# Transformer layer: three kinds of attention, then a convolved gated feed-forward

A Trainium2 kernel in Tile, and a series of changes to it. Each change is traced through the code, then its result is given.

The kernel normalises the input, projects it with split hi/lo `F32R` operands (`mm3`), and runs three kinds of attention: `fox` heads with forget gates, latent heads, and sliding-window heads. Dense heads run as units, where `unit` issues `dense_A` of one unit and then `dense_B` of the unit before it, and `run_fill` puts projection steps between them. The up and down projections use seven-product block forms (`up_pair`, `dn_chunk`) with a convolution and a gelu gate between them, and the down projection ends in plain groups. Most SBUF tiles come from one pool with the tags `s` (41 slots), `p` (6) and `pt` (2), and the PSUM tags `mm`, `tp` and `sc` have two slots each. Tracked tile accesses order the engines, and the feed-forward items are sorted by time and issued under `manual_schedule`, where each engine that it lists keeps the order of the list.

## The inputs

The reference program's inputs, by name, type and shape:

~~~text
x: float32 [1, 1024, 1024]
attn_pre_norm: float32 [1, 1024]
w_in: float32 [1, 1024, 1956]
forget_bias: float32 [1, 4]
swa_sinks: float32 [1, 8]
rel_bias: float32 [32, 8]
q_latent_norm: float32 [1, 256]
w_uq: float32 [1, 256, 384]
kv_latent_norm: float32 [1, 128]
w_ukv: float32 [1, 128, 512]
group_norm: float32 [1, 1024]
w_out: float32 [1, 1024, 1024]
attn_post_norm: float32 [1, 1024]
ffn_pre_norm: float32 [1, 1024]
w_up: float32 [1, 1024, 5632]
conv_w: float32 [1, 3, 5632]
conv_b: float32 [1, 5632]
w_down: float32 [1, 2816, 1024]
ffn_post_norm: float32 [1, 1024]
~~~

## The kernel

This version passes the check below. Parts that the changes do not touch are left out, as marked.

~~~python
from contextlib import ExitStack
import numpy as np
import concourse.bass as bass
import concourse.tile as tile
from concourse import mybir
from concourse._compat import with_exitstack
F32 = mybir.dt.float32
F32R = mybir.dt.float32r
BF16 = mybir.dt.bfloat16
AF = mybir.ActivationFunctionType
ALU = mybir.AluOpType
AX = mybir.AxisListType
PSUM = bass.MemoryType.PSUM
DRAM = bass.MemoryType.DRAM
P = 128
SEQ = 1024
D = 1024
NT = SEQ // P
NK = D // P
DFF = 2816
NC2 = DFF // P
EPS = 1e-6
NEG = -1e30
FORDER = ("K1a K1b Q1a Q1b rope CAa CAb CKa CKb Csq CBa CBb Qsq Css Crb k0 k1 Qss v0 v1 v2 v3 KAa Qrb KAb q0 q1 q2 q3 "
          "VAa VAb A2a SV A1a A1b A0a A0b A3a A3b MB A2b")
NFILL = (1, 3, 5)
RH = (1.002, 1.147, 1.241, 1.2, 1.96, 0.699)
PH = (1, 2, 2, 0, 1, 2)
LD, SP = 4, 2
SLOTS = 41
TAGS = {"tpd": "tp", "tps": "tp", "accd": "mm", "accs": "mm", "tpo": "sc", "tpo2": "tp", "tph": "tp", "pso": "mm",
        "psl": "tp", "bps": "tp", "psct": "mm", "psmk": "mm", "psmv": "tp", "psmq": "mm", "tpv": "tp", "bps2": "tp",
        "tpk": "tp"}
ENG = {"cth": "V", "ctl": "G", "uph": "V", "upl": "V", "dnh": "A", "dnl": "G", "tgh": "V", "tgl": "V", "woh": "A",
# ... lines 35 to 37 left out
NF = 6
NL = 8
CHUNKS = (2, 3, 3)
NS = sum(CHUNKS)
GROUPS = ((16, 17, 18), (19, 20, 21))
PRE = (0, NC2, 1, NC2 + 1, 2, NC2 + 2)[:NF]
NP = NF // 2
PB = 6
ABS = {"PN": -3.91, "U0": -3.427, "keys": -7.788, "w0": -4.979, "U1": -3.23, "w1": -3.623, "U2": -2.305,
# ... lines 47 to 51 left out
REL = {"Q": -0.965, "A0": 0.595, "A1": 0.092, "M10": 2.221, "B0": 1.243, "M11": 0.739, "O1": 2.446, "B1": 1.525,
       "M20": 2.627, "M21": 1.902, "O0": 2.761, "P": 3.706, "X": 1.747}
@with_exitstack
def trunk_kernel(ctx: ExitStack, tc: tile.TileContext, a: dict, out: bass.AP):
    nc = tc.nc
    V, A, G, T = nc.vector, nc.scalar, nc.gpsimd, nc.tensor
    cst = ctx.enter_context(tc.tile_pool(name="cst", bufs=1))
    slots = ctx.enter_context(tc.tile_pool(name="slots", bufs=SLOTS))
    small = ctx.enter_context(tc.tile_pool(name="small", bufs=6))
    dram = ctx.enter_context(tc.tile_pool(name="dram", bufs=1, space=DRAM))
    ps2 = ctx.enter_context(tc.tile_pool(name="ps2", bufs=2, space=PSUM))
    ps1 = ctx.enter_context(tc.tile_pool(name="ps1", bufs=2, space=PSUM))
    def E(k):
        return {"A": A, "V": V, "G": G}[ENG[k]]
    def scale_by(dst, src, s, eng):
        if eng is A:
            A.mul(dst, src, s)
        else:
            eng.tensor_scalar(out=dst, in0=src, scalar1=s, scalar2=None, op0=ALU.mult)
    def S(name, dt=F32, shape=(P, 1024), tag="s", bufs=None):
        return slots.tile(list(shape), dt, tag=tag, name=name, bufs=bufs)
    def sm(name, w, dt=F32):
        return small.tile([P, w], dt, tag=f"sm{w}", name=name)
    def bank(name, tag="mm", shape=(P, 512)):
        tag = TAGS.get(name, tag)
        return (ps2 if tag == "sc" else ps1).tile(list(shape), F32, tag=tag, name=name)
    def banks(name, shape=(P, 1024)):
        return ps2.tile(list(shape), F32, tag="sc", name=name)
    def load(dst, src):
        dst = dst.bitcast(F32) if dst.dtype == F32R else dst
        src = src.bitcast(F32) if src.dtype == F32R else src
        nc.sync.dma_start(out=dst, in_=src)
    def const(name, shape, src, dt=F32):
        t = cst.tile(list(shape), dt, name=name)
        load(t, src)
        return t
    def blk(i, n=P):
        return slice(i * n, (i + 1) * n)
    def rstd(dst, ssq, n):
        w = ssq.shape[-1]
        v = sm("var", w)
        V.tensor_scalar(out=v, in0=ssq, scalar1=1.0 / n, scalar2=EPS, op0=ALU.mult, op1=ALU.add)
        G.tensor_tensor(out=dst, in0=v, in1=mhalf[:, 0:w], op=ALU.pow)
    def square_sum(dst, src):
        for c in range(dst.shape[-1]):
            s = src[:, blk(c, 512)] if dst.shape[-1] > 1 else src
            j = small.tile([P, 512], BF16, tag="junk", name="junk", bufs=1)
            A.activation(j[:, 0:s.shape[-1]], s, AF.Square, accum_out=dst[:, c:c + 1])
    def square_sum2(dst, src):
        n = len(src)
        h = sm("sq2", 2 * n)
        for j in range(n):
            square_sum(h[:, 2 * j:2 * j + 2], src[j])
        h = h.rearrange("p (n two) -> p n two", two=2)
        V.tensor_tensor(out=dst, in0=h[:, :, 0], in1=h[:, :, 1], op=ALU.add)
    def copy_hi(dst, src, eng):
        if eng is V:
            V.tensor_copy(dst, src)
        else:
            A.copy(dst, src)
    def sub(dst, x, hi, eng=None):
        (eng or G).tensor_tensor(out=dst, in0=x, in1=hi.bitcast(F32), op=ALU.subtract)
    def mm3(ps, lh, ll, rh, rl, start, stop):
        T.matmul(ps, lhsT=lh, rhs=rh, start=start, stop=False)
        T.matmul(ps, lhsT=lh, rhs=rl, start=False, stop=False)
        T.matmul(ps, lhsT=ll, rhs=rh, start=False, stop=stop)
    KF0, QF0, CKV, CQ, KF1, QF1, KA, VA, QA = 0, 1, 2, 3, 5, 6, 7, 8, 9
    TG = 292
# ... lines 120 to 122 left out
    for i in (KF0, QF0):
        wkeys.append((("ct", i), a["wqk"][i], 1024))
    for j in range(4):
        wkeys.append((("tg", j), a["wtg"][j], 2 * TG))
    forder = FORDER.split()
    for s in forder:
        if s[:2] in ctile and s[2] == "a":
            wkeys.append((("ct", ctile[s[:2]]), a["wqk"][ctile[s[:2]]], 1024))
        elif s == "k0":
            wkeys.append((("ukv", 0), a["w_ukv"], 512))
        elif s == "q0":
            wkeys.append((("uq", 0), a["w_uq"], 1024))
    for k in (4, 5, 6, 7, 0, 1, 2, 3):
        wkeys.append((("wo", k), a["w_out"][k], 1024))
    for i in PRE:
        wkeys.append((("up", i), a["w_up"][i], 1024))
    windex = {k[0]: j for j, k in enumerate(wkeys)}
    wraw, wsp = {}, {}
# ... lines 141 to 158 left out
    def W(key, ld=LD, sp=SP):
        j = windex[key]
        w_ahead(j + ld, j + sp)
        return wsp[key]
    pp = const("pp", [P, 27], a["pp"])
    g_pre, g_ql, g_kvl, g_grp, g_ffn = (pp[:, 0:8], pp[:, 8:10], pp[:, 10:11], pp[:, 11:19], pp[:, 19:27])
    mhalf = cst.tile([P, 8], F32, name="mhalf")
    V.memset(mhalf, -0.5)
    warm = cst.tile([P, 8], F32, name="warm")
    A.copy(warm, mhalf)
    ones = cst.tile([P, P], F32, name="ones")
    V.memset(ones, 1.0)
    rst = cst.tile([P, NT], F32, name="rst")
    den = cst.tile([P, NT, 16], F32, name="den")
    ident = cst.tile([P, P], F32, name="ident")
    hTh = [S(f"hTh{k}", F32R) for k in range(NK)]
    hTl = [S(f"hTl{k}", F32R) for k in range(NK)]
    R = S("R")
    def xT_load(c, k, n):
        raw = S("xTraw", F32, (P, 2, 512))
        load(raw[:, 0:n], a["xT"][:, k:k + n, blk(c, 512)])
        return [raw[:, j] for j in range(n)]
    def xT_split(c, k, raw):
        cs = blk(c, 512)
        A.activation(hTh[k][:, cs], raw, AF.Identity, scale=g_pre[:, k:k + 1])
        V.scalar_tensor_tensor(out=hTl[k][:, cs], in0=raw, scalar=g_pre[:, k:k + 1], in1=hTh[k][:, cs].bitcast(F32),
                               op0=ALU.mult, op1=ALU.subtract)
    def x_load(c):
        xts = [S("xt") for tt in range(4)]
        for tt in range(4):
            load(xts[tt], a["x"][blk(4 * c + tt), :])
        return xts
    def row_stats(c, xts):
        ssq = sm("ssq4", 4)
        square_sum2(ssq, xts)
        rstd(rst[:, 4 * c:4 * c + 4], ssq, D)
    def row_bcast(c):
        A.copy(R[:, blk(c, 512)], along_free(rst[:, 4 * c:4 * c + 4]))
    def along_free(r):
        ps = bank("bps", "tp")
        for tt in range(4):
            dg = small.tile([P, P], F32, tag="dg", name="dg", bufs=2)
            V.tensor_scalar(out=dg, in0=ident, scalar1=r[:, tt:tt + 1], scalar2=None, op0=ALU.mult)
            T.matmul(ps[:, blk(tt)], lhsT=ones, rhs=dg, start=True, stop=True)
        return ps
    def ct_mm(ps, i, c):
        wh, wl = W(("ct", i))
        cs = blk(c, 512)
        for k in range(NK):
            mm3(ps, wh[:, blk(k)], wl[:, blk(k)], hTh[k][:, cs], hTl[k][:, cs], k == 0, k == NK - 1)
    ctmp = {}
    def ct_evac(ps, i, c):
        if c == 0:
            ctmp[i] = S(f"ct{i}")
        if i in (QF0, QF1) or i >= QA:
            V.scalar_tensor_tensor(out=ctmp[i][:, blk(c, 512)], in0=ps, scalar=0.125, in1=R[:, blk(c, 512)],
                                   op0=ALU.mult, op1=ALU.mult)
        else:
            V.tensor_tensor(out=ctmp[i][:, blk(c, 512)], in0=ps, in1=R[:, blk(c, 512)], op=ALU.mult)
        if c == 1 and i not in (VA, CKV, CQ, CQ + 1):
            load(cd[i], ctmp[i])
    cd = dram.tile([13, P, SEQ], F32, name="cd")
    vfd = dram.tile([NT, P, 256], F32, name="vfd")
    mvd = dram.tile([NT, P, 256], F32, name="mvd")
    mqd = dram.tile([4, P, SEQ], F32, name="mqd")
    mkd = dram.tile([2, P, SEQ], F32, name="mkd")
    krd = dram.tile([64, SEQ], F32, name="krd")
    fqd = dram.tile([4, 4, SEQ], F32, name="fqd")
    fkd = dram.tile([4, 4, SEQ], F32, name="fkd")
    bd0 = dram.tile([8, 384], F32, name="bd0")
    bd = dram.tile([P, 8 * 384], F32, name="bd")
    x2d = dram.tile([SEQ, D], F32, name="x2d")
    gd = dram.tile([NC2, P, SEQ], F32, name="gd")
    def step(f, *x):
        return lambda: f(*x)
    w0 = [(S("wraw"), S("wh", F32R), S("wl", F32R)) for j in range(2)]
    for j in range(2):
        wsp[wkeys[j][0]] = w0[j][1:]
    wpos[0] = wpos[1] = 2
    def w0_load(j, c):
        load(w0[j][0][:, blk(c, 512)], wkeys[j][1][:, blk(c, 512)])
    def w0_split(j, c):
        raw, hi, lo = [w[:, blk(c, 512)] for w in w0[j]]
        copy_hi(hi, raw, V)
        sub(lo, raw, hi)
# ... lines 244 to 251 left out
    vecs = cst.tile([P, 12], F32, name="vecs")
# ... lines 253 to 272 left out
    def tg_mm(ps, t):
        w = [W(("tg", j), 1, 1) for j in range(4)]
        for k in range(NK):
            wh, wl = w[k // 2]
            cs = blk(k % 2, TG)
            mm3(ps[:, 0:TG], hTh[k][:, blk(t)], hTl[k][:, blk(t)], wh[:, cs], wl[:, cs], k == 0, k == NK - 1)
    Z = cst.tile([P, 4, NT], F32, name="Z")
    kr = S("kr", F32, (P, NT, 32))
    def tg1(t):
        ps = bank("pstg")
        tg_mm(ps, t)
        vt = S("vt")
        A.mul(vt[:, 0:TG], ps[:, 0:TG], rst[:, t:t + 1])
        G.tensor_copy(kr[:, t, :], vt[:, 260:292])
        V.tensor_tensor(out=Z[:, :, t], in0=vt[:, 256:260], in1=fb, op=ALU.add)
        load(vfd[t], vt[:, 0:256])
# ... lines 289 to 304 left out
    def bias_line():
# ... lines 306 to 316 left out
        for j in range(4):
            t = S("bl", F32, (P, 768), tag="p", bufs=PB)
            load(t, flat[:, blk(j, 768)].broadcast_to([P, 768]))
            load(bd[:, blk(j, 768)], t)
# ... lines 321 to 323 left out
    nsink = cst.tile([P, 8], F32, name="nsink")
# ... lines 325 to 329 left out
    def forget():
# ... lines 331 to 335 left out
        lf = sm("flf", 32)
        V.scalar_tensor_tensor(out=lf, in0=z, scalar=0.0, in1=e, op0=ALU.min, op1=ALU.subtract)
        pf = sm("fpf", 32)
        lf3 = lf.rearrange("p (h t) -> p h t", t=NT)
# ... lines 340 to 354 left out
    def rope_k():
# ... lines 356 to 359 left out
        d = S("krdup", F32, (P, NT, P))
        tmp = S("krt")
        t1, t2 = kr[:, :, 0:16], kr[:, :, 16:32]
        u = [tmp[:, blk(j)].rearrange("p (t j) -> p t j", t=NT) for j in range(4)]
        for o_, x_, y_ in ((u[0], t1, cos), (u[1], t2, sin), (u[2], t1, sin), (u[3], t2, cos)):
            V.tensor_tensor(out=o_, in0=x_, in1=y_, op=ALU.mult)
        for b in (0, 32):
            V.tensor_tensor(out=d[:, :, b:b + 16], in0=u[0], in1=u[1], op=ALU.subtract)
            V.tensor_tensor(out=d[:, :, b + 16:b + 32], in0=u[2], in1=u[3], op=ALU.add)
        kt = S("krT")
# ... lines 370 to 376 left out
    rlat = cst.tile([P, 2, NT], F32, name="rlat")
    rbl = {}
    def lat_split(j, c):
        cs = blk(c, 512)
        if c == 0:
            lat[j] = (S("lath", F32R), S("latl", F32R))
        g = g_kvl if j == CKV else g_ql[:, j - CQ:j - CQ + 1]
        A.activation(lat[j][0][:, cs], ctmp[j][:, cs], AF.Identity, scale=g)
        V.scalar_tensor_tensor(out=lat[j][1][:, cs], in0=ctmp[j][:, cs], scalar=g, in1=lat[j][0][:, cs].bitcast(F32),
                               op0=ALU.mult, op1=ALU.subtract)
    def lat_sq(js):
        sq = [S("lsq") for j in js]
        for y, j in enumerate(js):
            A.activation(sq[y], ctmp[j], AF.Square)
        if len(js) == 2:
            G.tensor_tensor(out=sq[0], in0=sq[0], in1=sq[1], op=ALU.add)
        lat["sq", js[0]] = sq[0]
    def lat_ssq(js):
        x = 0 if js[0] == CKV else 1
        sq = lat["sq", js[0]]
        ps = bank("psl", "tp")
        for t in range(NT):
            T.matmul(ps[:, t:t + 1], lhsT=sq[:, blk(t)], rhs=ones[:, 0:1], start=True, stop=True)
        q = sm("lq", 8)
        V.tensor_copy(q, ps[:, 0:NT])
        rstd(rlat[:, x, :], q, 128 * len(js))
# ... lines 403 to 413 left out
    def mla_k(h2):
        wh, wl = W(("ukv", 0))
        kt = S("mkt")
        for c in range(2):
            ps = bank("psmk")
            mm3(ps, wh[:, blk(h2)], wl[:, blk(h2)], lat[CKV][0][:, blk(c, 512)], lat[CKV][1][:, blk(c, 512)], True, True)
            V.tensor_tensor(out=kt[:, blk(c, 512)], in0=ps, in1=rbl[0][:, blk(c, 512)], op=ALU.mult)
        load(mkd[h2], kt)
    def mla_v(t2):
        wh, wl = W(("ukv", 0))
        ps = bank("psmv")
        for j in range(2):
            t = 2 * t2 + j
            mm3(ps[:, blk(j, 256)], lat[CKV][0][:, blk(t)], lat[CKV][1][:, blk(t)], wh[:, 256:512], wl[:, 256:512], True, True)
        vt = S("mvt", F32, (P, 2, 256))
        for j in range(2):
            A.mul(vt[:, j], ps[:, blk(j, 256)], rlat[:, 0, 2 * t2 + j:2 * t2 + j + 1])
        load(mvd[2 * t2:2 * t2 + 2].rearrange("j p c -> p j c"), vt)
# ... lines 432 to 441 left out
    def dup(src, name):
        t = S(name)
        load(t[0:64, :], src)
        load(t[64:128, :], src)
        return t
# ... lines 447 to 450 left out
            vr = S("vr", F32, (P, NT, P))
            load(vr, src[:, :, 64 * h:64 * h + 128].rearrange("t p c -> p t c"))
            for e in range(2):
                v = S("v", F32R, (P, NT, P))
                es = blk(e, 64)
                copy_hi(v[:, :, 0:64], vr[:, :, es], E("vh"))
                sub(v[:, :, 64:128], vr[:, :, es], v[:, :, 0:64], E("vl"))
                vals[key, h + e] = v
        return vals[key, h]
    def fox_prep(h):
        rows = blk(h % 2, 64)
        el = E(f"fl{h}")
        kraw = dup(cd[(KF0, KF1)[h // 2], rows, :], "fkr")
        qraw = dup(cd[(QF0, QF1)[h // 2], rows, :], "fqr")
        kk, kl = S("fk", F32R), S("fkl", F32R)
        copy_hi(kk, kraw, E("fk"))
        sub(kl[0:64, :], kraw[0:64, :], kk[0:64, :], el)
        load(kl[64:68, :], fkd[:, h, :])
        q2, qf = S("fq", F32R), S("fqf", F32R)
        copy_hi(q2, qraw, E("fq"))
        load(qf[0:64, :], q2[0:64, :])
        load(qf[64:68, :], fqd[:, h, :])
        sub(q2[64:128, :], qraw[64:128, :], q2[64:128, :], el)
        heads["f", h] = dict(passes=[(q2, 128, kk), (qf, 68, kl)], v=values("f", h, vfd),
                             k=h // 2, e=h % 2, d=8 + h)
    def mla_prep(h):
        kraw, qraw = S("mkr"), S("mqr")
        load(kraw[0:64, :], mkd[h // 2, blk(h % 2, 64), :])
        load(kraw[64:128, :], krd)
        load(qraw, mqd[h])
        kh, kl = S("mkh", F32R), S("mkl", F32R)
        copy_hi(kh, kraw, E("mk"))
        sub(kl, kraw, kh, E("ml"))
        qh, ql = S("mqh", F32R), S("mql", F32R)
        copy_hi(qh, qraw, E("mq"))
        sub(ql, qraw, qh, E("ml"))
        heads["m", h] = dict(passes=[(qh, 128, kh), (ql, 128, kh), (qh, 128, kl)], v=values("m", h, mvd),
                             k=2 + h // 2, e=h % 2, d=12 + h)
    oBC = {}
    def pt_evac(tp, b0=0):
        pt = S("pt", F32R, (P, 2, 512), tag="pt", bufs=2)
        cs = slice(b0 * P, 4 * P)
        with tc.high_priority(100):
            copy_hi(pt[:, 0, cs], tp[:, b0 * P:], E("pth"))
            sub(pt[:, 1, cs], tp[:, b0 * P:], pt[:, 0, cs], V)
        return pt
    def add_halves(dst, src, e):
        es, xs = blk(e, 64), blk(1 - e, 64)
        t = small.tile([P, 256], F32, tag="ot", name="ot", bufs=2)
        tv = t if len(src.shape) == 2 else t.rearrange("p (a b) -> p a b", b=P)
        copy_hi(tv[es], src[xs], E("ah"))
        V.tensor_tensor(out=dst[es], in0=src[es], in1=tv[es], op=ALU.add)
    def dense_A(hd, pr):
        passes = hd["passes"]
        res = []
        sc = None
        for ii in range(2):
            i = 2 * pr + ii
            n = (i + 1) * P
            off = 0
            if n > 512 or ii == 0:
                sc = banks("scd")
            if n <= 512:
                off = 512 * ii
            elif n == 640:
                off = 128
            c0 = 0
            while c0 < n:
                c1 = min(n, (off + c0) // 512 * 512 + 512 - off)
                for x, (ql, rows, kl) in enumerate(passes):
                    T.matmul(sc[:, off + c0:off + c1], lhsT=ql[0:rows, blk(i)], rhs=kl[0:rows, c0:c1],
                             start=x == 0, stop=x == len(passes) - 1)
                    if c1 == n and x == 0:
                        T.matmul(sc[:, off + n - P:off + n], lhsT=identb, rhs=maskb, start=False, stop=False)
                c0 = c1
            s = sc[:, off:off + n]
            nm = sm("nm", 1)
            with tc.high_priority(100):
                V.tensor_reduce(out=nm, in_=s, axis=AX.X, op=ALU.max, negate=True)
            p = S("pd", tag="p", bufs=PB)
            A.activation(p[:, 0:n], s, AF.Exp, bias=nm, accum_out=den[:, i, hd["d"]:hd["d"] + 1])
            res.append(p)
        return res
    def dense_B(hd, pr, pp_):
        acc = bank("accd")
        for jp in range(pr + 1):
            tp = bank("tpd", "tp")
            d = int(jp == pr)
            for jj in range(2):
                j = 2 * jp + jj
                for ii in range(2):
                    if j <= 2 * pr + ii:
                        T.transpose(tp[:, blk(2 * jj + ii + (d if jj == 0 else 0))], pp_[ii][:, blk(j)], ident)
            pt = pt_evac(tp, d)
            ops = [(2 * jp, slice(d * P, (2 + d) * P), slice(0, 256)), (2 * jp + 1, slice((2 + d) * P, 512), slice(d * P, 256))]
            if d and pr:
# ... lines 547 to 549 left out
            for o, (j, bs, cs) in enumerate(ops):
                for x in range(2):
                    T.matmul(acc[:, cs], lhsT=hd["v"][:, j], rhs=pt[:, x, bs], start=j == 0 and x == 0,
                             stop=d == 1 and x == 1 and (o == len(ops) - 1 or (o == 0 and not pr)))
        if pr not in oBC:
# ... lines 555 to 557 left out
    def make_bias():
        base = bd[0:1, 0:1]
        for g in range(2):
            bias[g] = S(f"bias{g}", F32, (P, 4, 256))
            load(bias[g], bass.AP(tensor=base.tensor, offset=base.offset + 4 * g * 384 + 127,
                                  ap=[[8 * 384 - 1, P], [384, 4], [1, 256]]))
# ... lines 564 to 576 left out
    def swa_keys():
        for g in range(2):
            raw = dup(cd[KA, blk(g, 64), :], "skr")
            kk, kl = S("sk", F32R), S("skl", F32R)
            copy_hi(kk, raw, E("sk"))
            sub(kl[blk(g, 64), :], raw[blk(g, 64), :], kk[blk(g, 64), :], E("skl"))
            V.memset(kl[blk(1 - g, 64), :].bitcast(F32), 0.0)
            swk.append((kk, kl))
    swq = {}
    def swa_q(n):
# ... lines 587 to 596 left out
    def swa_A(n, g):
# ... lines 598 to 602 left out
        for h in range(4):
            T.matmul(sc[:, h, k0:], lhsT=q[:, 4 * g + h], rhs=kk[:, ks], start=True, stop=False)
            T.matmul(sc[:, h, k0:], lhsT=q[:, 4 * g + h], rhs=kl[:, ks], start=False, stop=True)
        p = S("ps", F32, (P, 4, 256), tag="p", bufs=PB)
        V.tensor_tensor(out=p[:, :, k0:], in0=sc[:, :, k0:], in1=bias[g][:, :, k0:], op=ALU.add)
        mx, nm, es = sm("mx4", 4), sm("nm4", 4), sm("es4", 4)
# ... lines 609 to 618 left out
    def swa_B(n, g, p, oA):
        acc = bank("accs", "mm", (P, 4, P))
        ws = (0, 1) if n else (1,)
        for w in ws:
            tp = bank("tps", "tp")
            for h in range(4):
                T.transpose(tp[:, blk(h)], p[:, h, blk(w)], ident)
            pt = pt_evac(tp)
            for x in range(2):
                T.matmul(acc, lhsT=va[g][:, n - 1 + w], rhs=pt[:, x], start=w == ws[0] and x == 0, stop=w == 1 and x == 1)
        for e in range(2):
            add_halves(oA[:, blk(g, 2)], acc[:, e::2], e)
    tokT = {}
    rga = cst.tile([P, NT], F32, name="rga")
# ... lines 633 to 655 left out
    def mixed2(t, part):
        on = tokT[t, part]
        o = S("ohl", F32R, (P, 2, 4, P))
        tp = bank("tpo2", "tp")
        for j in range(4):
            T.transpose(tp[:, blk(j)], on[:, blk(j)], ident)
        with tc.high_priority(100):
            copy_hi(o[:, 0], tp, E("m2"))
            sub(o[:, 1], tp, o[:, 0], V)
        tokT[t, part] = o
    zt, h2z, xr = {}, {}, {}
    def x_again(t):
        xr[t] = S("xr")
        load(xr[t], a["x"][blk(t), :])
# ... lines 670 to 704 left out
    def h2_T(c, ks=range(NK // 2)):
        for k2 in ks:
# ... lines 707 to 710 left out
            for kk in range(2):
# ... lines 712 to 717 left out
                if c == 0:
                    V.scalar_tensor_tensor(out=lo[:, kk], in0=tp, scalar=g, in1=hi[:, kk].bitcast(F32),
                                           op0=ALU.mult, op1=ALU.subtract)
            if c == 1:
                A.copy(hi, h2r[c, k2])
# ... lines 723 to 728 left out
    def up(i, c, alt=False):
# ... lines 730 to 733 left out
        if c == 0:
            ct2[i] = S("C", tag="p", bufs=PB)
        A.copy(ct2[i][:, blk(c, 512)], ps)
        if c == 1 and i >= NC2:
            for _, f in conv_gate(i - NC2, "s"):
                f()
    def conv_gate(j, tag="p"):
        us = {}
        def ident_(i):
            us[i] = S("u", tag=tag, bufs=PB if tag == "p" else None)
            A.activation(us[i], ct2[i], AF.Identity, bias=cw[:, i, 3:4], scale=cw[:, i, 2:3])
        def tap(i, d):
            V.scalar_tensor_tensor(out=us[i][:, d:], in0=ct2[i][:, 0:SEQ - d], scalar=cw[:, i, 2 - d:3 - d], in1=us[i][:, d:],
                                   op0=ALU.mult, op1=ALU.add)
            if d == 2:
                del ct2[i]
        def gate():
            A.activation(us[j], us[j], AF.Gelu_apprx_tanh)
        def prod():
            u = us[NC2 + j]
            V.tensor_tensor(out=u, in0=us[j], in1=u, op=ALU.mult)
            load(gd[j], u)
        up_ = NC2 + j
        return [(6.35, lambda: ident_(j)), (6.6, lambda: tap(j, 1)), (7.45, lambda: tap(j, 2)), (7.5, lambda: ident_(up_)),
                (8.2, gate), (8.45, lambda: tap(up_, 1)), (11.45, lambda: tap(up_, 2)), (12.45, prod)]
    def tt(eng, out_, x, y, op):
        eng.tensor_tensor(out=out_, in0=x, in1=y, op=op)
    hB = {}
    def h2_forms(k2):
        pairs = {"B11": (0, k2), "B12": (1, k2), "B21": (0, k2 + 2), "B22": (1, k2 + 2)}
        for n, key in pairs.items():
            hB[n, k2] = (h2h[key], h2l[key])
        b11, b12, b21, b22 = (h2r.pop(pairs[n]) for n in ("B11", "B12", "B21", "B22"))
        t1 = S("hf", F32, (P, 2, 512))
        tt(V, t1, b12, b11, ALU.subtract)
        tt(V, b12, b22, b12, ALU.subtract)
        tt(V, b22, b12, b11, ALU.add)
        tt(G, b21, b21, b22, ALU.subtract)
        for n, x in (("T2", b22), ("T1", t1), ("T3", b12), ("T4", b21)):
            hi, lo = S("hTf", F32R, (P, 2, 512)), S("hTf", F32R, (P, 2, 512))
            A.copy(hi, x)
            sub(lo, x, hi, V)
            hB[n, k2] = (hi, lo)
    FA = {"P1": "A11", "P2": "A12", "P3": "S4", "P4": "A22", "P5": "S1", "P6": "S2", "P7": "S3"}
    FB = {"P1": "B11", "P2": "B21", "P3": "B22", "P4": "T4", "P5": "T1", "P6": "T2", "P7": "T3"}
    LO, HI = slice(0, 512), slice(512, 1024)
    def split(x, eng=None):
        f = S("wf", F32R, (P, 2, 512))
        A.copy(f[:, 0], x)
        sub(f[:, 1], x, f[:, 0], eng or V)
        return f
    def up_pair(j, at):
        it = []
        e, f, ps = {}, {}, {}
        def raws():
            e["g"], e["u"] = S("wraw"), S("wraw")
            load(e["g"], a["w_up"][j])
            load(e["u"], a["w_up"][NC2 + j])
        def q(n):
            return {"A11": e["g"][:, LO], "A12": e["g"][:, HI], "A21": e["u"][:, LO], "A22": e["u"][:, HI]}[n]
        def s13(n):
            if "t" not in e:
                e["t"] = S("sf")
            if n == "S1":
                tt(G, e["t"][:, LO], q("A21"), q("A22"), ALU.add)
            else:
                tt(G, e["t"][:, HI], q("A11"), q("A21"), ALU.subtract)
        def form(n):
            x = {"S1": lambda: e["t"][:, LO], "S3": lambda: e["t"][:, HI], "S2": lambda: q("A21"),
                 "S4": lambda: q("A12")}.get(n, lambda: q(n))()
            f[n] = split(x)
        it += [(-10.9, raws), (-4.6, step(s13, "S1")), (-4.1, step(s13, "S3")),
               (-3.55, lambda: tt(G, q("A21"), e["t"][:, LO], q("A11"), ALU.subtract)),
               (-0.6, lambda: tt(G, q("A12"), q("A12"), q("A21"), ALU.subtract))]
        for n, tm in (("A11", -3.7), ("A12", -2.7), ("S2", -1.7), ("S1", -0.7), ("S3", 0.3), ("S4", 1.3), ("A22", 2.3)):
            it.append((tm, step(form, n)))
        def prod(n):
            if n == "P6":
                e["xz"] = banks("xz")
            ps[n] = {"P1": lambda: bank("p1", "mm"), "P2": lambda: bank("p2", "tp"), "P6": lambda: e["xz"][:, LO],
                     "P5": lambda: e["xz"][:, HI], "P7": lambda: bank("p7", "mm"), "P3": lambda: bank("p3", "tp"),
                     "P4": lambda: banks("p4", (P, 512))}[n]()
            fa = f.pop(FA[n])
            for k in range(4):
                hi, lw = hB[FB[n], k // 2]
                mm3(ps[n], fa[:, 0, blk(k)], fa[:, 1, blk(k)], hi[:, k % 2], lw[:, k % 2], k == 0, k == 3)
        for x, n in enumerate(("P1", "P2", "P6", "P5", "P7", "P3", "P4")):
            it.append((x, step(prod, n)))
        def s1():
            e["s"] = S("sq1", tag="pt", bufs=2)
            A.copy(e["s"][:, LO], ps["P1"])
        def c11():
            ct2[j] = S("C", tag="p", bufs=PB)
            tt(V, ct2[j][:, LO], ps["P2"], e["s"][:, LO], ALU.add)
        def s5():
            e["q"] = S("sq2", tag="pt", bufs=2)
            A.copy(e["q"][:, LO], ps["P5"])
        def rest():
            s, q_ = e["s"], e["q"]
            ct2[NC2 + j] = S("C", tag="p", bufs=PB)
            tt(V, q_[:, HI], ps["P7"], s[:, HI], ALU.add)
            tt(G, s[:, HI], s[:, HI], q_[:, LO], ALU.add)
            tt(G, ct2[NC2 + j][:, HI], q_[:, HI], q_[:, LO], ALU.add)
        it += [(1.1, s1), (2.1, c11), (3.1, lambda: tt(V, e["s"][:, HI], ps["P6"], e["s"][:, LO], ALU.add)), (4.1, s5),
               (5.1, rest), (6.1, lambda: tt(V, ct2[j][:, HI], ps["P3"], e["s"][:, HI], ALU.add)),
               (7.1, lambda: tt(V, ct2[NC2 + j][:, LO], ps["P4"], e["q"][:, HI], ALU.add))]
        it += conv_gate(j)
        return [(at + tm, fn) for tm, fn in it]
    def fill_ct(i, c):
        ps = bank("psct")
        ct_mm(ps, i, c)
        ct_evac(ps, i, c)
        if CKV <= i < KF1:
            lat_split(i, c)
    fsteps = {"rope": (0.9, rope_k), "Csq": (0, step(lat_sq, (CKV,))), "Css": (1.7, step(lat_ssq, (CKV,))),
              "Qsq": (0, step(lat_sq, (CQ, CQ + 1))), "Qss": (1.7, step(lat_ssq, (CQ, CQ + 1))),
              "Crb": (1.2, step(lat_rb, 0)), "Qrb": (1.2, step(lat_rb, 1)), "SV": (0.9, swa_values),
              "MB": (0.1, make_bias)}
    for j in range(4):
        fsteps[f"v{j}"] = (0.7, step(mla_v, j))
        fsteps[f"q{j}"] = (2.6, step(mla_q, j))
        fsteps[f"k{j}"] = (1.3, step(mla_k, j))
    for s, i in ctile.items():
        for c in range(2):
            fsteps[s + "ab"[c]] = (5.2, step(fill_ct, i, c))
    fill = [fsteps[s] for s in forder]
    n_fox = max(forder.index(s) for s in ("K1b", "Q1b")) + 1
    n_lat = max(forder.index(s) for s in ("k1", "v3", "q3", "rope")) + 1
    pos = [0]
    def run_fill(upto=None, cost=None):
        while pos[0] < len(fill) and (upto is None or pos[0] < upto):
            if cost is not None and cost[0] <= 0:
                break
            c, f = fill[pos[0]]
            pos[0] += 1
            f()
            if cost is not None:
                cost[0] -= c
    units = []
    for key, prep in (("f", fox_prep), ("m", mla_prep)):
        for h in range(4):
            units.append((prep, h, (0 if h < 2 else n_fox) if key == "f" else n_lat))
            for pr in range(4):
                units.append((key, h, pr))
    todo = [u for u in units if callable(u[0])]
    units = [u for u in units if not callable(u[0])]
    def prep_next():
        if todo:
            f, h, n = todo.pop(0)
            run_fill(upto=n)
            f(h)
    pend = [None]
    budget = [0.0]
    def unit(key, h, pr):
        p = dense_A(heads[key, h], pr)
        if pend[0] is not None:
            dense_B(*pend[0])
        pend[0] = (heads[key, h], pr, p)
# ... lines 892 to 899 left out
    def get_gpost():
        env["gpost"] = S("gpost")
        load(env["gpost"], a["post"][0:1, :].broadcast_to([P, D]))
    def swa_b(n, g):
        if n not in oA:
            oA[n] = S("oA", F32, (P, 4, P))
        swa_B(n, g, P_.pop((n, g)), oA[n])
    def swa_a(n, g):
        P_[n, g] = swa_A(n, g)
    last = units[-NL:]
    steps = {"keys": swa_keys, "q0": step(swa_q, 0), "gpost": get_gpost, "PN": prep_next, "DB": lambda: dense_B(*pend[0]),
             **{f"H{c}{k}": step(h2_T, c, (k,)) for c in range(2) for k in range(NK // 2)},
             **{f"F{c}{j}": step(up, i, c, j % 2 == 1 and c == 1) for c in range(2) for j, i in enumerate(PRE)}}
    for k in range(2):
        steps[f"T{k}"] = step(h2_forms, k)
    for j in range(8):
        steps[f"w{j}"] = step(w_ahead, wo_i + min(8, j + 3), wo_i + j + 1)
    for j in range(NL):
        steps[f"U{j}"] = step(unit, *last[j])
    per = {"Q": swa_q, "A0": lambda n: swa_a(n, 0), "A1": lambda n: swa_a(n, 1), "B0": lambda n: swa_b(n, 0),
           "B1": lambda n: swa_b(n, 1), "M10": lambda n: mixed1(n, 0, oA.pop(n)), "M11": lambda n: mixed1(n, 1),
           "M20": lambda n: mixed2(n, 0), "M21": lambda n: mixed2(n, 1), "O1": lambda n: out_proj(n, 1),
           "O0": lambda n: out_proj(n, 0), "P": post, "X": x_again}
    seq = [(at, f) for s, at in ABS.items() for f in [steps[s]]]
    for s, at in REL.items():
        seq += [(n + at, step(per[s], n)) for n in range(1 if s == "Q" else 0, NT)]
    seq.sort(key=lambda x: x[0])
    for j, (key, h, pr) in enumerate(units[:-NL]):
        if pr == PH[j // 4]:
            prep_next()
        unit(key, h, pr)
        budget[0] += RH[j // 4] * (1.2 + 1.3 * pr)
        if budget[0] > 0:
            run_fill(cost=budget)
    run_fill()
    for _, f in seq:
        f()
    items = []
    for j in range(NP, NC2):
        items += up_pair(j, 7 * (j - NP))
    tau = 7.0 * (NC2 - NP)
    yacc, touched = {}, set()
    dorder = ("P1", "P2", "P6", "P5", "P3", "P7", "P4")
    def acc_of(n, t):
        key, hf = {"P2": (t, 0), "P3": (t, 1), "P4": (t + 4, 0), "P7": (t + 4, 1), "P1": (("a", t), 0),
                   "P6": (("a", t), 1), "P5": (("b", t // 2), t % 2)}[n]
        if key not in yacc:
            yacc[key] = S("y")
        return yacc[key][:, blk(hf, 512)]
    nb = [0]
    def next_bank():
        nb[0] += 1
        r = nb[0] % 3
        return bank("dm", "mm") if r == 0 else bank("dt", "tp") if r == 1 else banks("ds", (P, 512))
    def dn_chunk(pairs, at):
        n = len(pairs)
        raw, tmp, forms, ps, it = {}, {}, {}, {}, []
        def raws(p):
            raw[p] = [S("draw") for x in range(4)]
            for x, src in enumerate((gd[p], a["w_down"][p], gd[NS + p], a["w_down"][NS + p])):
                load(raw[p][x], src)
        def q(p, m):
            g1, w1, g2, w2 = raw[p]
            return {"A11": g1[:, LO], "A21": g1[:, HI], "A12": g2[:, LO], "A22": g2[:, HI], "B11": w1[:, LO],
                    "B12": w1[:, HI], "B21": w2[:, LO], "B22": w2[:, HI]}[m]
        def sums(p, m):
            if p not in tmp:
                tmp[p] = tuple(S("sf") if pairs[0] == 0 else S("sf", tag="p", bufs=PB) for x in range(2))
            ts, tb = tmp[p]
            if m == "S1":
                tt(G, ts[:, LO], q(p, "A21"), q(p, "A22"), ALU.add)
            elif m == "T1":
                tt(G, tb[:, LO], q(p, "B12"), q(p, "B11"), ALU.subtract)
            elif m == "S2":
                tt(G, ts[:, HI], ts[:, LO], q(p, "A11"), ALU.subtract)
            elif m == "T2":
                tt(G, tb[:, HI], q(p, "B22"), tb[:, LO], ALU.subtract)
            elif m == "S4":
                tt(G, q(p, "A12"), q(p, "A12"), ts[:, HI], ALU.subtract)
            elif m == "T4":
                tt(G, q(p, "B21"), q(p, "B21"), tb[:, HI], ALU.subtract)
            elif m == "S3":
                tt(G, q(p, "A21"), q(p, "A11"), q(p, "A21"), ALU.subtract)
            elif m == "T3":
                tt(G, q(p, "B12"), q(p, "B22"), q(p, "B12"), ALU.subtract)
        def form(p, m, side):
            x = {"S1": lambda: tmp[p][0][:, LO], "S2": lambda: tmp[p][0][:, HI], "T1": lambda: tmp[p][1][:, LO],
                 "T2": lambda: tmp[p][1][:, HI], "S3": lambda: q(p, "A21"), "S4": lambda: q(p, "A12"),
                 "T3": lambda: q(p, "B12"), "T4": lambda: q(p, "B21")}.get(m, lambda: q(p, m))()
            forms[p, m] = split(x)
        def prod(name, t):
            ps[t] = next_bank()
            for x, p in enumerate(pairs):
                fa, fb = forms[p, FA[name]], forms[p, FB[name]]
                mm3(ps[t], fa[:, 0, blk(t)], fa[:, 1, blk(t)], fb[:, 0], fb[:, 1], x == 0, x == n - 1)
        def take(name, t):
            y = acc_of(name, t)
            if (name, t) not in touched:
                touched.add((name, t))
                A.copy(y, ps[t])
            else:
                tt(V, y, ps[t], y, ALU.add)
        for e, p in enumerate(pairs):
            it.append((-5 + 0.7 * e, step(raws, p)))
        order = [(p, m) for p in pairs for m in ("S1", "T1", "S2", "T2")]
        for x, (p, m) in enumerate(order):
            it.append((-3.2 + 0.55 * x, step(sums, p, m)))
        late = [(p, "S4") for p in pairs] + [(p, m) for p in pairs for m in ("S3", "T3")] + [(p, "T4") for p in pairs]
        for x, (p, m) in enumerate(late):
            it.append((n + 0.8 + 0.6 * x, step(sums, p, m)))
        for x, name in enumerate(dorder):
            t0 = x * n
            for e, p in enumerate(pairs):
                for s_, m in enumerate((FA[name], FB[name])):
                    it.append((t0 - n - 0.6 + (2 * e + s_) / 2, step(form, p, m, s_)))
            for t in range(4):
                it.append((t0 + t * n / 4, step(prod, name, t)))
                it.append((t0 + (t + 1) * n / 4 + 0.1, step(take, name, t)))
        return [(at + tm, fn) for tm, fn in it], 7 * n
    p0 = 0
    for n in CHUNKS:
        it, d = dn_chunk(tuple(range(p0, p0 + n)), tau)
        items += it
        p0 += n
        tau += d
    def combine(t):
        ac = {k: acc_of(k, t) for k in dorder}
        return [lambda: tt(V, ac["P2"], ac["P2"], ac["P1"], ALU.add), lambda: tt(G, ac["P6"], ac["P6"], ac["P1"], ALU.add),
                lambda: tt(V, ac["P1"], ac["P6"], ac["P5"], ALU.add), lambda: tt(V, ac["P3"], ac["P3"], ac["P1"], ALU.add),
                lambda: tt(G, ac["P6"], ac["P6"], ac["P7"], ALU.add), lambda: tt(V, ac["P7"], ac["P6"], ac["P5"], ALU.add),
                lambda: tt(V, ac["P4"], ac["P4"], ac["P6"], ALU.add)]
    gffs = []
    def get_gff():
        gffs.append(S("gff"))
        load(gffs[0], a["post"][1:2, :].broadcast_to([P, D]))
    def final(t):
        y, gff = yacc[t], gffs[0]
        xt = S("x2r")
        load(xt, x2d[blk(t), :])
        sq = sm("ysq2", 2)
        for c in range(2):
            hs = blk(c, 512)
            square_sum(sq[:, c:c + 1], y[:, hs])
            (V if t == NT - 1 and c else G).tensor_tensor(out=y[:, hs], in0=y[:, hs], in1=gff[:, hs], op=ALU.mult)
        s_, r = sm("zs", 1), sm("zr", 1)
        V.tensor_reduce(out=s_, in_=sq, axis=AX.X, op=ALU.add)
        rstd(r, s_, D)
# ... lines 1047 to 1053 left out
    def dn_group(tiles, at, last):
        n = len(tiles)
        raw, fg, fw, ps, it = {}, {}, {}, {}, []
        def raws(i):
            raw[i] = S("draw"), S("draw")
            load(raw[i][0], gd[i])
            load(raw[i][1], a["w_down"][i])
        def form(i, x):
            hi, lo = S("gf", F32R), S("gf", F32R)
            A.copy(hi, raw[i][x])
            sub(lo, raw[i][x], hi, V)
            (fw if x else fg)[i] = hi, lo
        def prod(t, c):
            ps[t, c] = next_bank()
            for x, i in enumerate(tiles):
                mm3(ps[t, c], fg[i][0][:, blk(t)], fg[i][1][:, blk(t)], fw[i][0][:, blk(c, 512)], fw[i][1][:, blk(c, 512)],
                    x == 0, x == n - 1)
        def take(t, c):
            y = yacc[t][:, blk(c, 512)]
            tt(V, y, ps[t, c], y, ALU.add)
            if last and c == 1:
                final(t)
        for e, i in enumerate(tiles):
            it.append((-6 + 0.5 * e, step(raws, i)))
            for x in range(2):
                it.append((-4.5 + e * 1.4 + 0.7 * x, step(form, i, x)))
        for t in range(NT):
            for c in range(2):
                t0 = (2 * t + c) * n / 4
                it.append((t0, step(prod, t, c)))
                it.append((t0 + n / 4 + 0.1, step(take, t, c)))
        return [(at + tm, fn) for tm, fn in it], 4 * n
    t_plain = tau
    for g, tiles in enumerate(GROUPS):
        it, d = dn_group(tiles, tau, g == len(GROUPS) - 1)
        items += it
        tau += d
    def combine_step(t, x):
        combine(t)[x]()
    for x in range(28):
        items.append((t_plain + 0.9 + 0.35 * x, step(combine_step, x // 7, x % 7)))
    items.append((t_plain + 4, get_gff))
    items.sort(key=lambda x: x[0])
    with tc.manual_schedule(engines={A.engine, V.engine, G.engine, T.engine}):
        for _, f in items:
# ... lines 1099 to 1136 left out
    def ptile(cols):
        return w[:, cols].reshape(NK, P, -1).transpose(1, 0, 2)
# ... lines 1139 to 1159 left out
def kernel(**inputs):
# ... lines 1161 to 1164 left out
    for name, v in layouts(inputs).items():
        arrays[f"in_{name}_dram"] = v
        aps[name] = nc.dram_tensor(f"in_{name}_dram", v.shape, mybir.dt.from_np(v.dtype), kind="ExternalInput").ap()
    out = nc.dram_tensor("out_0_dram", (1, SEQ, D), F32, kind="ExternalOutput").ap()
# ... lines 1169 to 1173 left out
~~~

## The check

Each version is built for the chip and then run in the instruction-level simulator with its race detector on. The run must end, and the outputs must be finite and agree with the reference within bounds. A version can fail by a data race (a PSUM bank conflict among them), a semaphore race, a deadlock, NaN or inf, wrong values, a read of memory that it has not written, or a refusal by the build. The simulator fills memory that was never written with NaN and refuses most reads of bytes that still belong to an earlier tile. Tile gives a tile its slot at its first write; tiles of one tag take their slots in the order in which the code first writes them, while other ready work may be reordered; a deadlock over slots is found when the kernel is built.

## Change 1, to the kernel above

~~~diff
--- before.py
+++ after.py
@@ -488,7 +488,7 @@
                              k=2 + h // 2, e=h % 2, d=12 + h)
     oBC = {}
     def pt_evac(tp, b0=0):
-        pt = S("pt", F32R, (P, 2, 512), tag="pt", bufs=2)
+        pt = S("pt", F32R, (P, 2, 512))
         cs = slice(b0 * P, 4 * P)
         with tc.high_priority(100):
             copy_hi(pt[:, 0, cs], tp[:, b0 * P:], E("pth"))
~~~

The change allocates the `pt` tile in `pt_evac` from the shared tag `s`, which has 41 slots, instead of its own two-slot tag `pt`. Two things are to be checked: whether a slot of tag `s` can come free for every `pt` beside the long-lived tiles of that tag, and whether no earlier-written `s` tile waits for a release that itself depends on that `pt`.

Counting from the five steps of `NFILL`, the budget up to unit ("f", 1, 2) is 21.2 and `CAa` to `CKb` cost 20.8, so `Csq` and `CBa` follow that unit. `s` then holds 16 `hTh`/`hTl`, `R`, `ct3`, `ct4`, `lath`/`latl` of two latents (4), `lsq`, head 2's `fk`, `fkl`, `fq`, `fqf`, three `v`, four `oBC`, two each of `wh`, `wl`, `wraw`: 41. The next `lath`, in `lat_split`, waits.

`unit` runs `dense_B` one unit late, so the `pt` tiles of (1, 2) are first written behind that `lath` in tag `s`. Two `tpd` banks fill `tp` until `pt_evac` reads them, and the third `tpd` waits. Hence `p` keeps the six `pd` of (1, 2), (1, 3) and (2, 0). `dense_A` of (2, 1) stops, and head 2's operands stay.

`CBb`'s `psct` queues in `mm` behind an `accd` that needs `pt`, and later first writes in `s` and `tp` queue behind that `lath` and the third `tpd`, so the fill steps that read the other holders stand still. Head 1's `v` needs matmuls with `rhs=pt`. `lath` waits for a release, every release for `pt`, and `pt` for `lath`.

Verdict: it deadlocks.

Result: the version deadlocked.

~~~text
DeadlockException: Deadlock detected!
Tile pd_1564 (needed by I-1565, InstActivation from kernel.py::531) is waiting for a slot of tag 'p' of pool 'slots' (bufs=6); all of that tag's slots are held by pd_1327, pd_1337, pd_1413, pd_1423, pd_1498, pd_1505.
Tile tpd_1450 (needed by I-1451, InstMatmult from kernel.py::543) is waiting for a slot of tag 'tp' of pool 'ps1' (bufs=2); all of that tag's slots are held by tpd_1426, tpd_1438.
[cut]
~~~

## Change 2, to the kernel above

~~~diff
--- before.py
+++ after.py
@@ -795,17 +795,17 @@
             if "t" not in e:
                 e["t"] = S("sf")
             if n == "S1":
-                tt(G, e["t"][:, LO], q("A21"), q("A22"), ALU.add)
+                tt(V, e["t"][:, LO], q("A21"), q("A22"), ALU.add)
             else:
-                tt(G, e["t"][:, HI], q("A11"), q("A21"), ALU.subtract)
+                tt(V, e["t"][:, HI], q("A11"), q("A21"), ALU.subtract)
         def form(n):
             x = {"S1": lambda: e["t"][:, LO], "S3": lambda: e["t"][:, HI], "S2": lambda: q("A21"),
                  "S4": lambda: q("A12")}.get(n, lambda: q(n))()
             f[n] = split(x)
         it += [(-10.9, raws), (-4.6, step(s13, "S1")), (-4.1, step(s13, "S3")),
-               (-3.55, lambda: tt(G, q("A21"), e["t"][:, LO], q("A11"), ALU.subtract)),
-               (-0.6, lambda: tt(G, q("A12"), q("A12"), q("A21"), ALU.subtract))]
-        for n, tm in (("A11", -3.7), ("A12", -2.7), ("S2", -1.7), ("S1", -0.7), ("S3", 0.3), ("S4", 1.3), ("A22", 2.3)):
+               (-3.55, lambda: tt(V, q("A21"), e["t"][:, LO], q("A11"), ALU.subtract)),
+               (1.05, lambda: tt(V, q("A12"), q("A12"), q("A21"), ALU.subtract))]
+        for n, tm in (("A11", -3.7), ("A12", -2.7), ("S2", -1.7), ("S1", -0.7), ("S3", 0.3), ("S4", 1.6), ("A22", 2.3)):
             it.append((tm, step(form, n)))
         def prod(n):
             if n == "P6":
@@ -967,15 +967,15 @@
                 tmp[p] = tuple(S("sf") if pairs[0] == 0 else S("sf", tag="p", bufs=PB) for x in range(2))
             ts, tb = tmp[p]
             if m == "S1":
-                tt(G, ts[:, LO], q(p, "A21"), q(p, "A22"), ALU.add)
+                tt(V, ts[:, LO], q(p, "A21"), q(p, "A22"), ALU.add)
             elif m == "T1":
-                tt(G, tb[:, LO], q(p, "B12"), q(p, "B11"), ALU.subtract)
+                tt(V, tb[:, LO], q(p, "B12"), q(p, "B11"), ALU.subtract)
             elif m == "S2":
-                tt(G, ts[:, HI], ts[:, LO], q(p, "A11"), ALU.subtract)
+                tt(V, ts[:, HI], ts[:, LO], q(p, "A11"), ALU.subtract)
             elif m == "T2":
-                tt(G, tb[:, HI], q(p, "B22"), tb[:, LO], ALU.subtract)
+                tt(V, tb[:, HI], q(p, "B22"), tb[:, LO], ALU.subtract)
             elif m == "S4":
-                tt(G, q(p, "A12"), q(p, "A12"), ts[:, HI], ALU.subtract)
+                tt(V, q(p, "A12"), q(p, "A12"), ts[:, HI], ALU.subtract)
             elif m == "T4":
                 tt(G, q(p, "B21"), q(p, "B21"), tb[:, HI], ALU.subtract)
             elif m == "S3":
@@ -1003,7 +1003,7 @@
             it.append((-5 + 0.7 * e, step(raws, p)))
         order = [(p, m) for p in pairs for m in ("S1", "T1", "S2", "T2")]
         for x, (p, m) in enumerate(order):
-            it.append((-3.2 + 0.55 * x, step(sums, p, m)))
+            it.append((-3.2 + 0.5 * x, step(sums, p, m)))
         late = [(p, "S4") for p in pairs] + [(p, m) for p in pairs for m in ("S3", "T3")] + [(p, "T4") for p in pairs]
         for x, (p, m) in enumerate(late):
             it.append((n + 0.8 + 0.6 * x, step(sums, p, m)))
~~~

The change moves four `up_pair` operations and five `sums` cases from `G` to `V`, delays the `S4` subtraction and its `form`, and tightens the spacing of `order`. Two things are to be checked: whether every in-place overwrite in `up_pair` and `sums` follows all reads of the old operand and precedes its `form`, and whether no `V` instruction waits for a slot that only a later `V` instruction releases.

In `up_pair`, `A21` is read by `S1` at -4.6 and `S3` at -4.1, overwritten at -3.55, and read by the form of `S2` at -1.7. `A12` is read by its own form at -2.7, overwritten at 1.05 and read by the form of `S4` at 1.6, before `P3` at 5. In `sums`, the `A12` forms end by 1.4, `S4` starts at n + 0.8, and its forms start at 3n - 0.6; `order` ends by 2.3, before the forms of its last pair at 4.4. On `G`, `S3`, `T3` and `T4` overwrite `A21`, `B12` and `B21` from 1.6n + 0.8 on, after `order` and the forms of `B21`, and before their own forms. Tracked accesses enforce each of these orders.

Each engine that `manual_schedule` lists follows the sorted list, so a circle needs a first write at which tiles with accesses still ahead fill the tag. In `up_pair`, `s` holds at most 28 `hB` operands, four `wraw`, four `wf` and one `sf`: 37 of 41. `C` on `V` is at most the fourth of six in `p`. The first chunk's `sf` at 129.8 joins 12 operands, three `wf` and eight `draw`. Later chunks put six `sf` in `p`, empty since 138.45 and again since 157.4. Their `draw` loads, which `V` waits for, bring `s` to at most 36 of 41. No `V` instruction needs a later one.

Verdict: it passes the check.

Result: the version passed the check.

## Change 3, to the kernel above

~~~diff
--- before.py
+++ after.py
@@ -967,15 +967,15 @@
                 tmp[p] = tuple(S("sf") if pairs[0] == 0 else S("sf", tag="p", bufs=PB) for x in range(2))
             ts, tb = tmp[p]
             if m == "S1":
-                tt(G, ts[:, LO], q(p, "A21"), q(p, "A22"), ALU.add)
+                tt(V, ts[:, LO], q(p, "A21"), q(p, "A22"), ALU.add)
             elif m == "T1":
-                tt(G, tb[:, LO], q(p, "B12"), q(p, "B11"), ALU.subtract)
+                tt(V, tb[:, LO], q(p, "B12"), q(p, "B11"), ALU.subtract)
             elif m == "S2":
-                tt(G, ts[:, HI], ts[:, LO], q(p, "A11"), ALU.subtract)
+                tt(V, ts[:, HI], ts[:, LO], q(p, "A11"), ALU.subtract)
             elif m == "T2":
-                tt(G, tb[:, HI], q(p, "B22"), tb[:, LO], ALU.subtract)
+                tt(V, tb[:, HI], q(p, "B22"), tb[:, LO], ALU.subtract)
             elif m == "S4":
-                tt(G, q(p, "A12"), q(p, "A12"), ts[:, HI], ALU.subtract)
+                tt(V, q(p, "A12"), q(p, "A12"), ts[:, HI], ALU.subtract)
             elif m == "T4":
                 tt(G, q(p, "B21"), q(p, "B21"), tb[:, HI], ALU.subtract)
             elif m == "S3":
~~~

The change issues the `S1`, `T1`, `S2`, `T2` and `S4` cases of `sums` on `V` instead of `G`, at unchanged times. Two things are to be checked: whether each first write of an `sf` tile on `V` gets its slot without needing a later `V` instruction, and whether the `T4`, `S3` and `T3` cases left on `G` stay ordered against the `V` accesses of the same tiles.

The first chunk's `sf` tiles are in `s`, first written at 129.8. There 12 `hB` operands of `P7`, `P3` and `P4`, three `wf` and eight `draw` still have accesses ahead in the list: 23 of 41. The second chunk writes its six `sf` in `p` from 143.8, and the last `conv_gate` leaves `p` after `prod` at 138.45. The third starts at 164.8, and the second's last `sf` read is `T4` at 157.4. The second chunk's loads, which `V` waits for, meet at most 14 `y`, eight `wf` and two old `draw` beside their own 12: 36. The third's loads bring `s` to at most 34. Every slot is free through earlier items alone.

On `G`, `S3` overwrites `A21`, which `S1` on `V` reads; `T3` overwrites `B12`, which `T1` reads; `T4` reads the half that `T2` writes. The `V` steps of `order` end by 2.85 for n = 3 and 0.65 for n = 2. These `G` steps start at 5.6 and 4.0, and their forms come later still. Tracked accesses turn each pair into a wait across the engines, so values and order hold.

Verdict: it passes the check.

Result: the version passed the check.

## Change 4, to the kernel above

~~~diff
--- before.py
+++ after.py
@@ -964,7 +964,7 @@
                     "B12": w1[:, HI], "B21": w2[:, LO], "B22": w2[:, HI]}[m]
         def sums(p, m):
             if p not in tmp:
-                tmp[p] = tuple(S("sf") if pairs[0] == 0 else S("sf", tag="p", bufs=PB) for x in range(2))
+                tmp[p] = S("sf", tag="p", bufs=PB), S("sf", tag="p", bufs=PB)
             ts, tb = tmp[p]
             if m == "S1":
                 tt(G, ts[:, LO], q(p, "A21"), q(p, "A22"), ALU.add)
@@ -1003,7 +1003,7 @@
             it.append((-5 + 0.7 * e, step(raws, p)))
         order = [(p, m) for p in pairs for m in ("S1", "T1", "S2", "T2")]
         for x, (p, m) in enumerate(order):
-            it.append((-3.2 + 0.55 * x, step(sums, p, m)))
+            it.append((-3.2 + 0.5 * x, step(sums, p, m)))
         late = [(p, "S4") for p in pairs] + [(p, m) for p in pairs for m in ("S3", "T3")] + [(p, "T4") for p in pairs]
         for x, (p, m) in enumerate(late):
             it.append((n + 0.8 + 0.6 * x, step(sums, p, m)))
~~~

The change allocates every chunk's `sf` tiles in `sums` from the six-slot tag `p` and shortens the spacing of the `order` steps from 0.55 to 0.5. Two things are to be checked: whether each `sums` result is still written before the `form` that reads it, and whether the first chunk's `sf` tiles leave slots in `p` for the last `up_pair`'s `C` and `u` tiles.

With 0.5 spacing the first chunk writes `S2` and `T2` of pair 0 at 130.8 and 131.3, and of pair 1 at 132.8 and 133.3. Their forms run from 134.4 to 135.9, and those of `S1` and `T1` from 136.4. In a chunk of three pairs the last `T2` is at 2.3 and its form at 4.9. Every result precedes its reader.

First writes in `p` come as `C` 21 at 128.1, pair 0's `sf` at 129.8 and 130.3, `C` 43 at 131.1, pair 1's `sf` at 131.8 and 132.3, and only then `u` 21 at 132.35. The `u` tiles of pair 20 go free with `prod` at 131.45 and its store, and pair 1's two `sf` take their slots. Two `C` and four `sf` fill all six.

`u` 21 is first written by `ident_` on `A`. `C` 21 is released by `tap(i, 2)`, which needs `u` 21; `C` 43 is released behind `u` 43, which follows in the tag. The four `sf` wait for `A.copy` calls from 134.4 on, behind `ident_` in `A`'s fixed order. Nothing frees a slot, so the build finds a deadlock.

Verdict: it deadlocks.

Result: the version deadlocked.

~~~text
DeadlockException: Deadlock detected!
Tile u_8856 (needed by I-8857, InstActivation from kernel.py::744) is waiting for a slot of tag 'p' of pool 'slots' (bufs=6); all of that tag's slots are held by C_8759, C_8825, sf_8785, sf_8786, sf_8835, sf_8836.
If the tiles on a line above must be live at the same time, raise bufs= for their tag or give some of them another tag.
  line 1169, in kernel: with tile.TileContext(nc, schedule_with_timeline_sim=True) as tc:
~~~
